# A change to a kernel

A Trainium2 kernel in Tile. Each change is traced through the code before it is run; then its result is given, and at the end why.

## The inputs

From the reference program:

~~~python
D_MODEL = 1024
BATCH = 1
SEQ = 512
DEPTH = 1
EPS = 1e-6
D_FF = 2816
FFN_RES_WEIGHT = 0.5
CONV_DIM = D_MODEL
CONV_K = 3
GLA_HEADS = 4
GLA_DK = D_MODEL // 2 // GLA_HEADS
GLA_DV = D_MODEL // GLA_HEADS
GLA_QK = GLA_HEADS * GLA_DK
GLA_V = GLA_HEADS * GLA_DV
GATE_RANK = 16
GATE_TAU = 16.0
CHUNK = 64
IN_SIZES = (CONV_DIM, CONV_DIM, CONV_DIM, GLA_QK, GLA_QK, GLA_V, GATE_RANK, GLA_V, D_MODEL, D_MODEL)
IN_COLS = sum(IN_SIZES)
SPLIT_POINTS = tuple(int(s) for s in np.cumsum(IN_SIZES)[:-1])
GRID_W = 64
NA_HEADS = 8
NA_HEAD_DIM = 64
NA_WIDTH = NA_HEADS * NA_HEAD_DIM
NA_ROWS = 8
NA_COLS = 16
RET_HEADS = 4
RET_QK_DIM = 64
RET_V_DIM = 2 * RET_QK_DIM
RET_QK_WIDTH = RET_HEADS * RET_QK_DIM
RET_V_WIDTH = RET_HEADS * RET_V_DIM
RET_CHUNK = 128
ROPE_BASE = 10000.0
MIX_WIDTH = NA_WIDTH + RET_V_WIDTH
IN_WIDTH = 3 * NA_WIDTH + 2 * RET_QK_WIDTH + 2 * RET_V_WIDTH
D_FF_2 = 4 * D_MODEL
NEG = -1e30
F32 = jnp.float32
_drawn_inputs = setup_inputs
def setup_inputs(seed=0):
    out = dict(first_inputs(seed))
    for name, value in second_inputs(seed + 1).items():
        if name != "x":
            out[name + "_2"] = value
    return out
def setup_inputs(seed=0):
    import zlib
    import numpy as np
    out = dict(_drawn_inputs(seed))
    spreads = {}
    factors = {'norm_ffn1_g': 3.689,
     'gate_b': 3.791,
     'gla_norm_g': 8.0,
     'norm_ffn2_g': 6.05,
     'na_rpb_2': 127.178,
     'ret_norm_gain_2': 18.836,
     'norm_mix_2': 3.119,
     'norm_mlp_2': 9.711,
     'norm_final_2': 19.085}
    for name, (base, spread) in spreads.items():
        noise = np.random.default_rng([zlib.crc32(name.encode()), seed]).standard_normal(out[name].shape)
        drawn = base * np.exp(spread * noise) if base else spread * noise
        out[name] = __import__('jax').numpy.asarray(drawn.astype(out[name].dtype))
    for name, factor in factors.items():
        out[name] = (out[name] * factor).astype(out[name].dtype)
    return out
~~~

## The kernel

This version passes the check below. Parts that the changes do not touch are left out, as marked.

~~~python
from collections import deque
from contextlib import ExitStack
import numpy as np
import concourse.bass as bass
import concourse.tile as tile
from concourse import mybir
from concourse._compat import with_exitstack
F32 = mybir.dt.float32
F32R = mybir.dt.float32r
I32 = mybir.dt.int32
AF = mybir.ActivationFunctionType
ALU = mybir.AluOpType
AX = mybir.AxisListType
P = 128
S = 512
D = 1024
KD = 8
DFF = 2816
KF = 22
DFF2 = 4096
# ... lines 21 to 31 stand in the diff
        self.tok, self.pre, self.box = tok, pre, box
        step = 2 if tok else 4
        self.chunks = [(k, min(step, kt - k)) for k in range(0, kt, step)]
def timeline(events):
    events = sorted(events, key=lambda e: e[0])
    now = 0
    for at, f in events:
        while now < at:
            now += 1
            yield
        f()
class Core:
    def __init__(self, ctx, tc):
        self.tc = tc
        nc = self.nc = tc.nc
        self.const = ctx.enter_context(tc.tile_pool(name="const", bufs=1))
        self.big = ctx.enter_context(tc.tile_pool(name="big", bufs=1))
        self.stat = ctx.enter_context(tc.tile_pool(name="stat", bufs=10))
        self.small = ctx.enter_context(tc.tile_pool(name="small", bufs=4))
        self.wp = ctx.enter_context(tc.tile_pool(name="wp", bufs=3))
        self.bias = ctx.enter_context(tc.tile_pool(name="bias", bufs=4))
        self.wr = ctx.enter_context(tc.tile_pool(name="wr", bufs=4))
        self.ps = ctx.enter_context(tc.tile_pool(name="ps", bufs=4, space=bass.MemoryType.PSUM))
# ... lines 55 to 61 left out
    def t(self, dt=F32, shape=(P, S)):
        s = self.free_slots.popleft()
        self.low = min(self.low, len(self.free_slots))
        a = self.big.tile(list(shape), dt, tag=f"s{s}", name=f"s{s}")
        self.slot_of[id(a)] = (s, a)
        return a
    def drop(self, *tiles):
        for a in tiles:
            s, _ = self.slot_of.pop(id(a))
            self.free_slots.append(s)
    def sm(self, n, tag, dt=F32):
        return self.small.tile([P, n], dt, tag=tag, name=tag)
    def acc(self):
        return self.ps.tile([P, S], F32, tag="acc", name="acc")
    def ma(self):
        return self.pm.tile([P, S], F32, tag="ma", name="ma")
# ... lines 78 to 84 left out
    def spawn(self, gen):
        self.side.append(gen)
# ... lines 87 to 90 left out
    def load(self, c):
# ... lines 92 to 98 left out
    def split_w(self, c, raw):
        g, k0, nk = c
        n = nk * (512 if g.tok else P * len(g.ops))
        hi = self.wp.tile([P, 1024], F32R, tag="hi", name="hi")
        lo = self.wp.tile([P, 1024], F32R, tag="lo", name="lo")
        self.nc.scalar.activation(hi[:, :n], raw[:, :n], AF.Copy)
        self.nc.vector.tensor_tensor(lo[:, :n], raw[:, :n], hi[:, :n].bitcast(F32), ALU.subtract)
        return hi, lo
    def run(self, load_x, split_x):
# ... lines 108 to 111 left out
        first = ((0,), (1,), (2, 3), (4, 5), (6, 7))
        for j, xs in enumerate(first):
            for m in xs:
                load_x(m)
            if j < 4:
                raws[j] = self.load(chunks[j])
        for j, xs in enumerate(first):
# ... lines 119 to 122 left out
            if j == 2:
                raws[4] = self.load(chunks[4])
        for i, (g, k0, nk) in enumerate(chunks):
            for j in range(i, i + 4):
                if j < len(chunks) and j not in raws:
                    raws[j] = self.load(chunks[j])
# ... lines 129 to 131 left out
            if k0 == 0:
# ... lines 133 to 135 left out
                g.acc = [self.acc() for _ in range(4 if g.tok else len(g.ops))]
            hi, lo = parts[i]
            for kk in range(nk):
                k = k0 + kk
                st, sp = k == 0, k == g.kt - 1
                if g.tok:
                    xh, xl = g.ops[0][k]
                    wh, wl = hi[:, kk * 512:kk * 512 + 512], lo[:, kk * 512:kk * 512 + 512]
                    for b in range(4):
                        a, l = xh[:, b * P:b * P + P], xl[:, b * P:b * P + P]
                        nc.tensor.matmul(g.acc[b], lhsT=a, rhs=wh, start=st, stop=False)
# ... lines 147 to 149 left out
                else:
                    for m, op in enumerate(g.ops):
# ... lines 152 to 155 left out
                        wh, wl = hi[:, o:o + P], lo[:, o:o + P]
                        nc.tensor.matmul(g.acc[m], lhsT=wh, rhs=xh, start=st, stop=False)
# ... lines 158 to 160 left out
            if k0 + nk == g.kt:
                self.done.append(g)
# ... lines 163 to 175 left out
    def col(self, name, m):
        c = GAIN[name] + m
        return self.cst[:, c:c + 1]
    def split(self, src, scale=None):
        nc = self.nc
        hi, lo = self.t(F32R), self.t(F32R)
        if scale is None:
            nc.scalar.activation(hi, src, AF.Copy)
            nc.vector.tensor_tensor(lo, src, hi.bitcast(F32), ALU.subtract)
        else:
            nc.scalar.activation(hi, src, AF.Copy, scale=scale)
            nc.vector.scalar_tensor_tensor(lo, src, scale, hi.bitcast(F32), ALU.mult, ALU.subtract)
        return hi, lo
    def square_sum(self, total, src, scale=1.0, eng=None):
        nc = self.nc
        if total is None:
            total = self.t()
            nc.scalar.activation(total, src, AF.Square, scale=scale)
            return total
        sq = self.t()
        nc.scalar.activation(sq, src, AF.Square, scale=scale)
        (eng or nc.gpsimd).tensor_tensor(total, total, sq, ALU.add)
        self.drop(sq)
        return total
    def rsqrt(self, y, m):
        v = self.nc.vector
        n = y.shape[1]
        i, a = self.sm(n, f"ni{n}", I32), self.sm(n, f"na{n}")
        v.tensor_scalar(i, m.bitcast(I32), 1, None, ALU.logical_shift_right)
        v.tensor_scalar(y.bitcast(I32), i, -1.0, MAGIC, ALU.mult, ALU.add)
        for _ in range(3):
            self.newton(y, m, a)
    def newton(self, y, m, a):
# ... lines 209 to 211 left out
        v.scalar_tensor_tensor(y, a, 1.5, y, ALU.add, ALU.mult)
# ... lines 213 to 216 left out
    def rows(self, y):
        ps = self.ma()
        for b in range(4):
            self.nc.tensor.transpose(ps[:, b * P:b * P + P], y[:, b:b + 1].to_broadcast([P, P]), self.ident)
        return ps
    def spread(self, y):
        r = self.t()
        self.nc.scalar.activation(r, self.rows(y), AF.Copy)
        return r
    def norm(self, box, totals, mode="plain"):
        for _ in range(4):
            yield
        ps = self.ma()
        for n, a in enumerate(totals):
            self.col_sums(ps, 4 * n, a)
        m = self.sm(4, "nm")
        y = self.sm(4, "ny")
        self.nc.vector.tensor_scalar(m, ps[:, 0:4], 1.0 / D, EPS, ALU.mult, ALU.add)
        if mode == "twice":
            m2 = self.sm(8, "nm2")
            self.nc.vector.tensor_scalar(m2[:, 0:4], ps[:, 4:8], 1.0 / D, None, ALU.mult)
        self.drop(*totals)
        self.rsqrt(y, m)
        box["y"] = y
        if mode == "twice":
            z = self.sm(4, "nz")
            v = self.nc.vector
            v.tensor_tensor(m2[:, 4:8], m2[:, 0:4], y, ALU.mult)
            v.tensor_tensor(m2[:, 4:8], m2[:, 4:8], y, ALU.mult)
            m3 = self.sm(4, "nm")
            v.tensor_scalar(m3, m2[:, 4:8], 1.0, EPS, ALU.mult, ALU.add)
            self.rsqrt(z, m3)
            s = self.sm(4, "ns")
            v.tensor_tensor(s, z, y, ALU.mult)
            box["s"] = s
        for _ in range(6 if mode == "twice" else 3):
            yield
        if mode == "twice":
            box["S"] = self.spread(s)
# ... lines 256 to 263 stand in the diff
    v_.tensor_tensor(t, t, y, ALU.mult)
    v_.tensor_tensor(w2, t, t, ALU.mult)
    v_.tensor_scalar(u, w2, 1.0 / 19, 1.0 / 17, ALU.mult, ALU.add)
    for n in (15, 13, 11, 9, 7, 5, 3, 1):
        v_.tensor_tensor(u, u, w2, ALU.mult)
        v_.tensor_scalar(u, u, 1.0 / n, None, ALU.add)
    v_.tensor_tensor(u, u, t, ALU.mult)
# ... lines 271 to 277 stand in the diff
def plan_swiglu(c, w_gu, w_down, x, xs, box, gain, after):
    nc = c.nc
    h = {}
    def gate_up(j):
        def evac(ps):
            r = box["R"]
            s, u = c.t(), c.t()
            nc.vector.tensor_tensor(s, ps[0], r, ALU.mult)
            nc.scalar.activation(s, s, AF.Silu)
            nc.gpsimd.tensor_tensor(s, s, r, ALU.mult)
            nc.vector.tensor_tensor(u, ps[1], s, ALU.mult)
            h[j] = c.split(u)
            c.drop(s, u)
            if j == KF - 1:
                c.drop(r)
                for m in range(KD):
                    c.drop(*xs[m])
        return evac
    def down(g):
        def evac(ps):
            for i in range(2):
                m = 2 * g + i
                nc.vector.scalar_tensor_tensor(x[m], ps[i], 0.5, x[m], ALU.mult, ALU.add)
# ... lines 301 to 305 left out
    for j in range(KF):
        c.plan.append(Group(w_gu[j], KD, [xs, xs], gate_up(j), box=box))
    for g in range(4):
        c.plan.append(Group(w_down[g], KF, [h, h], down(g)))
class Final:
# ... lines 311 to 314 left out
    def __call__(self, m):
# ... lines 316 to 318 left out
        else:
            sq = c.t()
            nc.scalar.activation(sq, self.x[m], AF.Square)
            self.late.append(sq)
# ... lines 323 to 326 left out
    def close(self):
        c, nc, x = self.c, self.c.nc, self.x
        ps = c.ma()
# ... lines 330 to 335 left out
        m, y, a = c.sm(4, "nm"), c.sm(4, "ny"), c.sm(4, "na4")
        nc.vector.tensor_scalar(m, ps[:, 0:4], 1.0 / D, EPS, ALU.mult, ALU.add)
# ... lines 338 to 342 left out
        nc.scalar.activation(rs, r, AF.Copy)
# ... lines 344 to 352 left out
    def __init__(self, c, x, gain, mode="plain"):
        self.c, self.x, self.gain, self.mode = c, x, gain, mode
# ... lines 355 to 363 left out
    def sums(self, m, eng=None):
# ... lines 365 to 370 left out
def plan_mixer(c, w, w_v, w_glr, x, src, gwu, after):
    nc = c.nc
    xs, box = src.xs, src.box
    q, k, v, on, cs, os_, m1, ms, cf = {}, {}, {}, {}, {}, {}, {}, {}, {}
    gl = {}
    B64 = lambda a: a.rearrange("p (n c) -> p n c", c=64)
    wide = lambda a: a.unsqueeze(2).to_broadcast([P, 8, 64])
    def qk(g):
        def evac(ps):
            for i in range(2):
                dst, j, scale = (q, 2 * g + i, P ** -0.5) if g < 2 else (k, 2 * g - 4 + i, 1.0)
                dst[j] = c.t()
                nc.vector.scalar_tensor_tensor(dst[j], ps[i], scale, box["R"], ALU.mult, ALU.mult)
# ... lines 384 to 387 left out
    def values(g):
        def evac(ps):
            for b in range(4):
                v[b, g] = c.t()
                nc.scalar.activation(v[b, g], ps[b], AF.Copy, scale=box["y"][:, b:b + 1])
# ... lines 393 to 395 left out
    def gla():
        v_, a_, p_ = nc.vector, nc.scalar, nc.gpsimd
        one = c.ones[:, 0:1]
        units = [(h, pr) for h in range(4) for pr in range(4)]
        st, live, prep, o = {}, {}, {}, {}
        ysum = c.sm(16, "gm")
        def prep1(h):
            ps = c.ma()
            nc.tensor.matmul(ps, lhsT=gwu[:, h * P:h * P + P], rhs=gl["lr"][0:16, :], start=True, stop=True)
            z, e = c.t(), c.t()
            gb = c.cst[:, C_GB + h:C_GB + h + 1]
            a_.activation(e, ps, AF.Abs, bias=gb)
            v_.tensor_scalar(z, ps, gb, 0.0, ALU.add, ALU.min)
            a_.activation(e, e, AF.Exp, scale=-1.0)
            a_.activation(e, e, AF.Ln, bias=one)
            prep[h] = (z, e)
        def prep2(h):
            z, b = prep[h]
            v_.tensor_tensor(z, z, b, ALU.subtract)
            v_.tensor_tensor_scan(b, c.reset, z, 0.0, ALU.mult, ALU.add)
# ... lines 416 to 419 left out
            a_.activation(ep, z, AF.Exp, scale=1.0 / 16)
            a_.activation(em, z, AF.Exp, scale=-1.0 / 16)
            f = c.sm(28, "gf")
            v_.tensor_copy(f[:, 0:8], ref)
            v_.tensor_tensor(
                f[:, 8:16].rearrange("p (r n) -> p r n", n=2), last.unsqueeze(2).to_broadcast([P, 4, 2]),
# ... lines 426 to 430 left out
            a_.activation(f, f, AF.Exp, scale=1.0 / 16)
            prep[h] = (ep, em, z, b, f)
        def prep3(h):
            ep, em, ks, qi, f = prep[h]
            p_.tensor_tensor(ep, ep, q[h], ALU.mult)
# ... lines 436 to 441 left out
            four = lambda a: a.unsqueeze(2).to_broadcast([P, 4, 64])
# ... lines 443 to 445 left out
            prep[h] = (ep, em, ks, qi, cr, f)
            st[h, 0] = None
            o[h] = (c.t(), c.t())
        def part_a(h, pr):
            qr, kr, ks, qi, cr, f = prep[h]
            s, n = slice(pr * P, pr * P + P), 64 * pr
            ps = c.ma()
            nc.tensor.matmul(ps[:, 0:P], lhsT=kr[:, s], rhs=qr[:, s], start=True, stop=True)
            nc.tensor.matmul(ps[0:64, 64:P], lhsT=cr[:, n:n + 64], rhs=cr[:, 256 + n:320 + n], start=True, stop=True)
            nc.tensor.transpose(ps[:, P:2 * P], ks[:, s], c.ident)
            sc = c.sct[pr % 2]
            kt = c.t(shape=(P, P))
            a_.activation(kt, ps[:, P:2 * P], AF.Copy)
            v_.copy_predicated(sc, c.mask, ps[:, 0:P])
            live[h, pr] = (sc, kt)
        def part_b(h, pr):
            sc, kt = live[h, pr]
            if pr < 3:
                f = prep[h][5]
                vo = 256 * (h % 2)
                ps = c.ma()
                nc.tensor.matmul(ps[:, 0:256], lhsT=kt, rhs=v[pr, h // 2][:, vo:vo + 256], start=True, stop=True)
                new = st[h, pr + 1] = c.t(shape=(P, 256))
                if pr == 0:
                    v_.tensor_copy(new, ps[:, 0:256])
                else:
                    v_.scalar_tensor_tensor(new, st[h, pr], f[:, 24 + pr:25 + pr], ps[:, 0:256], ALU.mult, ALU.add)
            c.drop(kt)
        def part_c(h, pr):
            sc, kt = live.pop((h, pr))
            qi = prep[h][3]
            vv = v[pr, h // 2]
            ps = c.ma()
            s = st.pop((h, pr))
            for d in range(2):
                vo = 256 * (h % 2) + P * d
                out = ps[:, P * d:P * d + P]
                nc.tensor.matmul(out, lhsT=vv[:, vo:vo + P], rhs=sc, start=True, stop=s is None)
                if s is not None:
                    nc.tensor.matmul(
                        out, lhsT=s[:, P * d:P * d + P], rhs=qi[:, pr * P:pr * P + P], start=False, stop=True
                    )
            for d in range(2):
                a_.activation(o[h][d][:, pr * P:pr * P + P], ps[:, P * d:P * d + P], AF.Copy)
            if s is not None:
                c.drop(s)
            if pr == 3:
                c.drop(*prep[h][:5])
        def head_sum(h):
            tot = c.square_sum(None, o[h][0])
            live[h] = c.square_sum(tot, o[h][1])
        def head_mean(h):
            pt = c.ma()
            tot = live.pop(h)
            c.col_sums(pt, 0, tot)
            c.drop(tot)
            v_.tensor_scalar(ysum[:, 4 * h:4 * h + 4], pt[:, 0:4], 1.0 / 256, EPS, ALU.mult, ALU.add)
        def head_roots():
            live["y"] = c.sm(16, "gy")
            c.rsqrt(live["y"], ysum)
# ... lines 506 to 509 left out
        def head_scale(h):
            r = c.spread(live["y"][:, 4 * h:4 * h + 4])
# ... lines 512 to 517 left out
        ev = []
        step = 4
        for h in range(4):
            t0 = 17 + 4 * step * h
            ev += [(t0 - 16, lambda h=h: prep1(h)), (t0 - 12, lambda h=h: prep2(h)), (t0 - 8, lambda h=h: prep3(h))]
            for pr in range(4):
                t = t0 + step * pr
                ev += [
                    (t, lambda h=h, pr=pr: part_a(h, pr)),
                    (t + 3, lambda h=h, pr=pr: part_b(h, pr)),
                    (t + 8, lambda h=h, pr=pr: part_c(h, pr)),
                ]
            t = t0 + 4 * step + 6
            ev += [(t, lambda h=h: head_sum(h)), (t + 5, lambda h=h: head_mean(h))]
        t += 7
        ev += [(t, head_roots), (62, c.log_decay)]
        for h in range(4):
            ev.append((t + 4 + 2 * h, lambda h=h: head_scale(h)))
        return timeline(ev)
    def conv(m):
        def evac(ps):
# ... lines 539 to 544 left out
            nc.vector.scalar_tensor_tensor(y[:, 1:], a[:, :-1], c.col("cw1", m), y[:, 1:], ALU.mult, ALU.add)
            nc.vector.scalar_tensor_tensor(y[:, 2:], a[:, :-2], c.col("cw0", m), y[:, 2:], ALU.mult, ALU.add)
# ... lines 547 to 582 left out
    def merge_gla(j):
        def evac(ps):
# ... lines 585 to 588 left out
            nc.gpsimd.tensor_tensor(s, s, m1[j], ALU.add)
# ... lines 590 to 596 left out
    def proj(g):
        def evac(ps):
            for i in range(2):
                m = 2 * g + i
                nc.vector.tensor_tensor(x[m], ps[i], x[m], ALU.add)
# ... lines 602 to 607 left out
    for g in range(4):
        c.plan.append(Group(w[next(it)], KD, [xs, xs], qk(g), box=box))
    c.plan.append(Group(w_glr, KD, [xs], glr))
    for g in range(2):
        c.plan.append(Group(w_v[g], KD, [xs], values(g), tok=True))
    for g in range(4):
        c.plan.append(Group(w[next(it)], KD, [xs, xs], conv(2 * g)))
        c.plan.append(Group(w[next(it)], KD, [xs, xs], conv(2 * g + 1)))
        c.plan.append(Group(w[next(it)], KD, [xs, xs], conv_out(g)))
    for j in range(KD):
        c.plan.append(Group(w[next(it)], KD, [xs, cs], merge_conv(j)))
    for g in range(4):
        c.plan.append(Group(w[next(it)], KD, [xs, xs], gate_o(g)))
    for j in range(KD):
        c.plan.append(Group(w[next(it)], KD, [xs, os_], merge_gla(j)))
    for g in range(4):
        c.plan.append(Group(w[next(it)], KD, [ms, ms], proj(g)))
MIX_ORDER = (0, 4, 5, 6, 7, 1, 2, 3)
def plan_attention(c, w, w_rv, w_out, x, src, rpbw, dram, after):
    nc = c.nc
    xs, box = src.xs, src.box
    v_, a_, p_ = nc.vector, nc.scalar, nc.gpsimd
    nq, nk, nv, nvt, rr, rv, ms = {}, {}, {}, {}, {}, {}, {}
    st, dw, o, rg = {}, {}, {}, {}
    scaled = set()
    at = {m: i for i, m in enumerate(MIX_ORDER)}
    perm_n = lambda a: a.rearrange("p (r b c) -> p r b c", b=4, c=16)
    perm_p = lambda a: a.rearrange("p (b r c) -> p r b c", b=4, c=16)
    BAND = [0, 8, 24, 32]
    def new_x(m):
        v_.scalar_tensor_tensor(x[m], x[m], c.col("gf", m), box["R"], ALU.mult, ALU.mult)
# ... lines 639 to 670 stand in the diff
            sc = 1.0 if kind == "q" else 0.125
            v_.scalar_tensor_tensor(a, ps[0], sc, box["S"], ALU.mult, ALU.mult)
            v_.scalar_tensor_tensor(b, ps[1], sc, box["S"], ALU.mult, ALU.mult)
            t = c.t()
            cos, sin = st["cos"], st["sin"]
            def first():
                p_.tensor_tensor(t, a, cos, ALU.mult)
                p_.tensor_tensor(u, b, sin, ALU.mult)
            def second():
                v_.tensor_tensor(t, t, u, ALU.subtract)
                p_.tensor_tensor(a, a, sin, ALU.mult)
# ... lines 682 to 692 stand in the diff
            st[kind] = c.spawn(timeline([(0, first), (3, second), (6, third)]))
        return evac
    def ret_values(ps):
        for b in range(4):
            rv[b] = c.t()
            a_.activation(rv[b], ps[b], AF.Copy, scale=box["s"][:, b:b + 1])
        for n in ("dist", "q", "k"):
# ... lines 700 to 734 stand in the diff
        def spreads(h):
            ps = c.ma()
            c.col_sums(ps, 0, sq[h])
            c.drop(sq[h])
            v_.tensor_scalar(sums[:, 4 * h:4 * h + 4], ps[:, 0:4], 1.0 / P, EPS, ALU.mult, ALU.add)
        def roots():
            st["y"] = c.sm(16, "gy")
# ... lines 742 to 748 stand in the diff
            c.drop(r)
            scaled.add(h)
# ... lines 751 to 762 stand in the diff
        return timeline(ev)
    def close(h):
        if h in scaled and h in rg:
            def part():
                ms[at[4 + h]] = c.split(rg[h])
                c.drop(rg[h], o[h])
            p_.tensor_tensor(rg[h], rg[h], o[h], ALU.mult)
            c.spawn(timeline([(2, part)]))
    def ret_gate(g):
        def evac(ps):
            for i in range(2):
                h = 2 * g + i
                rg[h] = c.t()
                v_.tensor_tensor(rg[h], ps[i], box["S"], ALU.mult)
                a_.activation(rg[h], rg[h], AF.Silu)
            if g == 1:
                c.drop(box["S"])
                for m in range(KD):
# ... lines 781 to 784 left out
    def heads(kind):
        def evac(ps):
            for i, (dst, j) in enumerate(kind):
                n, r = perm_n(ps[i]), perm_n(box["S"])
                if dst is nq:
                    nq[j] = c.t()
                    v_.tensor_tensor(perm_p(nq[j]), n, r, ALU.mult)
                elif dst is nk:
                    nk[j] = c.t()
                    v_.tensor_tensor(nk[j], ps[i], box["S"], ALU.mult)
# ... lines 795 to 800 left out
                        v_.tensor_tensor(d, rows(ps[i], b), rows(box["S"], b), ALU.mult)
            if (len(nq), len(nvt)) == (1, 4):
                st["na"] = c.spawn(attend())
            if new_left:
                for _ in range(2):
                    new_x(new_left.pop(0))
        return evac
    new_left = list(range(KD))
    def attend():
        units = [(2 * j + i, p) for j in range(4) for p in range(2) for i in range(2)]
        nc.scalar.preload_act_table_set("natural_log_exp_and_others")
        live, bias, out = {}, {}, {}
# ... lines 813 to 819 left out
        def mask_bias(h):
            b = bias[h].rearrange("p (d r c) -> p d r c", d=3, c=32)
            m = c.nmask.rearrange("p (d c) -> p d c", c=32).unsqueeze(2).to_broadcast([P, 3, 8, 32])
            p_.tensor_tensor(b, b, m, ALU.add)
        def values(half, b):
            ps = c.ma()
            for i in range(2):
                for j in range(2):
                    o = 256 * (b % 2) + P * i
                    nc.tensor.transpose(
                        ps[:, 256 * i + P * j:256 * i + P * j + P], nvt[2 * half + j, b // 2][:, o:o + P], c.ident
                    )
            nv[b, half] = c.t()
            a_.activation(nv[b, half], ps, AF.Copy)
            if b % 2:
                c.drop(nvt[2 * half, b // 2], nvt[2 * half + 1, b // 2])
        def part_a(h, p):
            j, r = h // 2, slice(64 * (h % 2), 64 * (h % 2) + 64)
            ps = c.ma()
            keys = nk[j][r].rearrange("p (r c) -> p r c", c=64)
            for i in range(2):
                b = 2 * p + i
                nc.tensor.matmul(
                    ps[:, 256 * i:256 * i + 256], lhsT=nq[j][r, b * P:b * P + P], rhs=keys[:, :, BAND[b]:BAND[b] + 32],
                    start=True, stop=True,
                )
            e = c.t()
            mx, sm = (c.stat.tile([P, 2], F32, tag=n, name=n) for n in ("mx", "sm"))
            v_.scalar_tensor_tensor(e, ps, 0.125, bias[h][:, 256 * p:256 * p + 512], ALU.mult, ALU.add)
            v_.tensor_reduce(mx, e.rearrange("p (b k) -> p b k", b=2), AX.X, ALU.max, negate=True)
            for i in range(2):
                w = e[:, 256 * i:256 * i + 256]
                a_.activation(w, w, AF.Exp, bias=mx[:, i:i + 1], accum_out=sm[:, i:i + 1])
            live[h, p] = (e, sm)
            if p and h % 2:
                c.drop(nq[j], nk[j])
        def part_b(h, p):
            e, sm = live[h, p]
            v_.reciprocal(sm, sm)
            ps = c.ma()
            for i in range(4):
                nc.tensor.transpose(ps[:, i * P:i * P + P], e[:, i * P:i * P + P], c.ident)
            a_.activation(e, ps, AF.Copy)
        def part_c(h, p):
            e, sm = live.pop((h, p))
            j, d = h // 2, 64 * (h % 2)
            if (h % 2, p) == (0, 0):
                out[j] = c.t()
            ps = c.ma()
            for i in range(2):
                for k in range(2):
                    o = 256 * k + 64 * (h % 4)
                    nc.tensor.matmul(
                        ps[:, 64 * i:64 * i + 64], lhsT=e[:, 256 * i + P * k:256 * i + P * k + P],
                        rhs=nv[2 * p + i, h // 4][:, o:o + 64], start=k == 0, stop=k == 1,
                    )
            c.drop(e)
            v_.tensor_tensor(
                out[j][:, 256 * p:256 * p + 256].rearrange("p (b n) -> p b n", b=2)[:, :, d:d + 64],
                ps[:, 0:P].rearrange("p (b n) -> p b n", b=2), sm.unsqueeze(2).to_broadcast([P, 2, 64]), ALU.mult,
            )
        def part_d(j):
            ps = c.ma()
            for b in range(4):
                nc.tensor.transpose(ps[:, b * P:b * P + P], out[j][:, b * P:b * P + P], c.ident)
            hi, lo = c.t(F32R), c.t(F32R)
            a_.activation(perm_n(hi), perm_p(ps), AF.Copy)
            v_.tensor_tensor(perm_n(lo), perm_p(ps), perm_n(hi.bitcast(F32)), ALU.subtract)
            ms[at[j]] = (hi, lo)
# ... lines 889 to 892 left out
        ev = [(0, lambda: load_bias(0)), (1, lambda: load_bias(1))]
        for b in range(4):
            ev += [(b, lambda b=b: values(0, b)), (NA_HALF + b, lambda b=b: values(1, b))]
        for i, (h, p) in enumerate(units):
            t = NA_FIRST + int(NA_STEP * i)
            if p == 0:
                ev.append((t - 4, lambda h=h: mask_bias(h)))
                if h + 2 < 8:
                    ev.append((t, lambda h=h: load_bias(h + 2)))
            ev += [
                (t, lambda h=h, p=p: part_a(h, p)), (t + 4, lambda h=h, p=p: part_b(h, p)),
                (t + 7, lambda h=h, p=p: part_c(h, p)),
            ]
            if h % 2 and p:
                ev.append((t + 11, lambda h=h: part_d(h // 2)))
        return timeline(ev)
    def proj(g):
        def evac(ps):
            for i in range(2):
                m = 2 * g + i
                v_.tensor_tensor(x[m], ps[i], x[m], ALU.add)
# ... lines 914 to 919 left out
    def begin():
        st["dist"] = c.spawn(distances())
    c.plan.append(Group(w[0], KD, x2, rotary("q"), pre=begin, box=box))
    c.plan.append(Group(w[1], KD, x2, rotary("k"), box=box))
    c.plan.append(Group(w_rv, KD, [xs], ret_values, tok=True))
    kinds = [[(nq, 0), (nk, 0)], [(nvt, 0), (nvt, 1)], [(nq, 1), (nk, 1)], [(nq, 2), (nk, 2)], [(nvt, 2), (nvt, 3)], [(nq, 3), (nk, 3)]]
    for i, kind in enumerate(kinds):
        c.plan.append(Group(w[2 + i], KD, x2, heads(kind)))
    for g in range(2):
        c.plan.append(Group(w[8 + g], KD, x2, ret_gate(g)))
    for g in range(4):
        c.plan.append(Group(w_out[g], KD, [ms, ms], proj(g)))
def plan_mlp(c, w_up, w_down, x, src, after):
# ... lines 933 to 935 left out
    for half in range(2):
        h = {}
        def up(g, h=h, half=half):
# ... lines 939 to 950 left out
        def down(g, h=h, half=half):
            def evac(ps):
                for i in range(2):
                    m = 2 * g + i
                    nc.vector.tensor_tensor(x[m], ps[i], x[m], ALU.add)
# ... lines 956 to 959 left out
                        after(m)
            return evac
        for g in range(HT // 2):
            c.plan.append(Group(w_up[half * (HT // 2) + g], KD, [xs, xs], up(g), box=box))
        for g in range(4):
            c.plan.append(Group(w_down[4 * half + g], HT, [h, h], down(g)))
@with_exitstack
def layers_kernel(
    ctx: ExitStack, tc: tile.TileContext, xt, cst, ident, mask, nmask, gwu, rpbw, cos, sin, dist,
    f1_gu, f1_dn, mix_w, mix_v, mix_glr, f2_gu, f2_dn, at_w, at_rv, at_out, up, dn, out,
):
    nc = tc.nc
    ctx.enter_context(tc.manual_schedule())
    c = Core(ctx, tc)
    c.cst = c.const.tile([P, C_N], F32, name="cst")
    c.ident = c.const.tile([P, P], F32, name="ident")
    c.ones = c.const.tile([P, P], F32, name="ones")
    c.mask = c.const.tile([P, P], I32, name="mask")
# ... lines 978 to 985 stand in the diff
    nc.scalar.preload_act_table(AF.Silu)
    nc.sync.dma_start(out=c.cst, in_=cst)
    x = {m: c.t() for m in range(KD)}
    nc.vector.memset(c.ones, 1.0)
    nc.gpsimd.memset(c.reset, 1.0)
    nc.gpsimd.memset(c.reset.rearrange("p (n c) -> p n c", c=P)[:, :, 0:1], 0.0)
    for t in c.sct:
        nc.gpsimd.memset(t, 0.0)
    nc.vector.tensor_tensor(c.gfm, c.cst[:, GAIN["gf"]:GAIN["gf"] + 8], c.cst[:, GAIN["gm2"]:GAIN["gm2"] + 8], ALU.mult)
    n1 = Next(c, x, "g1")
    n1.box["gen"] = c.spawn(timeline([(m // 2 + 1, lambda m=m: n1.sums(m, nc.vector)) for m in range(KD)]))
    n2 = Next(c, x, "gm")
    plan_swiglu(c, f1_gu, f1_dn, x, n1.xs, n1.box, "gm", n2)
    n3 = Next(c, x, "g3")
    plan_mixer(c, mix_w, mix_v, mix_glr, x, n2, gw, n3)
    n4 = Next(c, x, "gf", "twice")
    plan_swiglu(c, f2_gu, f2_dn, x, n3.xs, n3.box, "gf", n4)
    n5 = Next(c, x, "gp")
    plan_attention(
        c, at_w, at_rv, at_out, x, n4, rpbw, {"cos": cos, "sin": sin, "dist": dist}, n5
    )
    fin = Final(c, x, out)
    plan_mlp(c, up, dn, x, n5, fin)
    def load_x(m):
        nc.sync.dma_start(out=x[m], in_=xt[m])
        if m == KD - 1:
            for t, src in ((c.ident, ident), (c.mask, mask), (c.nmask, nmask), (gw, gwu)):
                nc.sync.dma_start(out=t, in_=src)
    warm = c.ma()
    for _ in range(8):
        nc.tensor.matmul(warm[:, 0:P], lhsT=c.ones, rhs=c.ones, start=True, stop=True)
    c.run(load_x, n1.divide)
    fin.close()
def _pack(w, cols, wide=256, rows=None):
    k = w.shape[0] // P
    g = len(cols) // wide
    return np.ascontiguousarray(w[:, cols].reshape(k, P, g, wide).transpose(2, 1, 0, 3))
def _tiles(*starts):
    return np.concatenate([np.arange(s, s + P) for s in starts])
def _layout(i):
    f = {n: np.asarray(a) for n, a in i.items()}
    col8 = lambda a: a.reshape(-1, P).T
    a = {}
    a["xt"] = f["x"][0].T.reshape(KD, P, S)
    dec = np.concatenate([f["ret_decay_fwd_2"][0], f["ret_decay_bwd_2"][0]])
    a["cst"] = np.concatenate(
        [col8(v) for v in (
# ... lines 1033 to 1039 stand in the diff
    cols = np.arange(64)
    start = np.clip(cols - 8, 0, 48)
    nm = np.zeros((P, 3, 32), np.float32)
    for n, (b, band) in enumerate(((0, 0), (1, 8), (3, 32))):
        for qc in range(16):
            kc = band + np.arange(32)
            s = start[b * 16 + qc]
            nm[qc::16, n, (kc < s) | (kc >= s + 16)] = -1e30
    a["nmask"] = nm.reshape(P, 96)
    a["gwu"] = f["gate_w_up"][0]
    rpb = f["na_rpb_2"][0]
    wide = np.zeros((8, 15, 80), np.float32)
    wide[:, :, 16:47] = rpb
    win = np.zeros((16, 8, 3, 15, 32), np.float32)
    for qc in range(16):
        for n in range(3):
            o = 16 + 15 - 8 * n - qc
            win[qc, :, n] = wide[:, :, o:o + 32]
    a["rpbw"] = win.reshape(16, 8, 3, 480)
    inv = np.float32(1) / (np.float32(10000) ** (np.arange(0, 64, 2, dtype=np.float32) / np.float32(64)))
# ... lines 1060 to 1066 stand in the diff
        a[f"f{n}_dn"] = _pack(f[f"ffn{n}_w_down"][0], np.arange(D))
    w = f["w_in"][0]
    cb, cc, cu, q, k, v, lr, r, ga, gb = np.cumsum([0, D, D, D, 512, 512, D, 16, D, D]).tolist()
    parts = [_pack(w, np.concatenate([np.arange(q, q + 512), np.arange(k, k + 512)]))]
    for m in range(0, KD, 2):
        parts.append(_pack(w, _tiles(
            cc + m * P, cu + m * P, cc + m * P + P, cu + m * P + P, cb + m * P, cb + m * P + P)))
    def pairs(start, other):
        two = np.concatenate([w[:, start:start + D], other], axis=1)
        return _pack(two, np.concatenate([_tiles(j * P, D + j * P) for j in range(KD)]))
    parts.append(pairs(ga, f["w_out_conv"][0]))
    parts.append(_pack(w, np.arange(r, r + D)))
    parts.append(pairs(gb, f["w_out_gla"][0]))
    parts.append(_pack(f["w_o"][0], np.arange(D)))
    a["mix_w"] = np.concatenate(parts)
    a["mix_v"] = _pack(w, np.arange(v, v + D), 512)
    lrw = np.zeros((D, P), np.float32)
    lrw[:, :16] = w[:, lr:lr + 16]
    a["mix_glr"] = _pack(lrw, np.arange(P), P)[0]
    w = f["w_in_2"][0]
    rot = np.concatenate([np.arange(h * 64 + o, h * 64 + o + 32) for o in (0, 32) for h in range(4)])
    heads = _tiles(0, 512, 1024, 1152, 128, 640, 256, 768, 1280, 1408, 384, 896)
    a["at_w"] = _pack(w, np.concatenate([1536 + rot, 1792 + rot, heads, np.arange(2560, 3072)]))
    a["at_rv"] = _pack(w, np.arange(2048, 2560), 512)[0]
    a["at_out"] = _pack(f["w_out_2"][0], np.arange(D))[:, :, list(MIX_ORDER)]
    a["up"] = _pack(f["w_up_2"][0], np.arange(DFF2))
    wd = f["w_down_2"][0]
    a["dn"] = np.concatenate([_pack(wd[:DFF2 // 2], np.arange(D)), _pack(wd[DFF2 // 2:], np.arange(D))])
    return {n: np.ascontiguousarray(v) for n, v in a.items()}
_INS = [
    "xt", "cst", "ident", "mask", "nmask", "gwu", "rpbw", "cos", "sin", "dist", "f1_gu", "f1_dn", "mix_w",
    "mix_v", "mix_glr", "f2_gu", "f2_dn", "at_w", "at_rv", "at_out", "up", "dn",
]
_OUT = ((KD, P, S), "float32")
def kernel(**inputs):
# ... lines 1102 to 1106 left out
    for name in _INS:
        arr = laid[name]
        arrays[f"in_{name}_dram"] = arr
        args.append(nc.dram_tensor(f"in_{name}_dram", arr.shape, mybir.dt.from_np(arr.dtype), kind="ExternalInput").ap())
    args.append(nc.dram_tensor("out_0_dram", _OUT[0], mybir.dt.from_np(np.dtype(_OUT[1])), kind="ExternalOutput").ap())
# ... lines 1112 to 1114 left out
    return np.ascontiguousarray(r.results[0]["out_0_dram"].reshape(D, S).T)[None]
~~~

## The check

Each version is built for the chip and then run in the instruction-level simulator with its race detector on. The run must end, and the outputs must be finite and agree with the reference within bounds. A version can fail by a data race, a semaphore race, a deadlock, NaN or inf, wrong values, a read of memory that it has not written, or a refusal by the build. The simulator fills memory that was never written with NaN and refuses most reads of bytes that still belong to an earlier tile. Tile gives a tile its slot at its first write; tiles of one tag take their slots in the order in which the code first writes them, while other ready work may be reordered; a deadlock over slots is found when the kernel is built.

## Change 1, to the kernel above

~~~diff
--- before.py
+++ after.py
@@ -21,11 +21,11 @@
 EPS = 1e-6
 MAGIC = float(0x5F3759DF)
 NSLOT = 72
-RET_STEP, NA_FIRST, NA_STEP, NA_HALF = 1.5, 6, 2.25, 25
+RET_FIRST, RET_STEP, NA_FIRST, NA_STEP, NA_HALF = 6, 4, 6, 2.25, 25
 GAIN = {
     n: i * 8 for i, n in enumerate(["g1", "gm", "g3", "gf", "gm2", "gp", "gl", "gn", "cw0", "cw1", "cw2"])
 }
-C_GB, C_RG, C_DEC, C_N = 88, 92, 96, 104
+C_GB, C_RG, C_DEC, C_N = 88, 92, 96, 108
 class Group:
     def __init__(self, w, kt, ops, evac, tok=False, pre=None, box=None):
         self.w, self.kt, self.ops, self.evac = w, kt, ops, evac
@@ -256,8 +256,8 @@
         box["R"] = self.spread(y)
 def log_decay(c):
     v_, a_ = c.nc.vector, c.nc.scalar
-    z = c.cst[:, C_DEC:C_DEC + 8]
-    y, w2, t, u = (c.sm(8, f"lg{i}") for i in range(4))
+    z = c.cst[:, C_DEC:C_DEC + 12]
+    y, w2, t, u = (c.sm(12, f"lg{i}") for i in range(4))
     a_.activation(y, z, AF.Exp)
     v_.tensor_scalar(t, y, -1.0, 2.0, ALU.mult, ALU.add)
     v_.reciprocal(t, t)
@@ -271,7 +271,7 @@
     v_.tensor_scalar(c.lg, u, -2.0, None, ALU.mult)
     v_.tensor_scalar(t, y, -1.0, 1.0, ALU.mult, ALU.add)
     a_.activation(w2, t, AF.Ln)
-    near = c.sm(8, "lgi", I32)
+    near = c.sm(12, "lgi", I32)
     v_.tensor_scalar(near, y, 0.5, None, ALU.is_gt)
     v_.copy_predicated(c.lg, near, w2)
     v_.tensor_scalar(c.nlg, c.lg, -1.0, None, ALU.mult)
@@ -639,32 +639,27 @@
         if m == KD - 1:
             c.drop(box["R"])
     def distances():
-        d = {}
         lg = c.lg
         def load():
-            st["cos"], st["sin"] = c.t(), c.t()
+            st["cos"], st["sin"], st["pos"] = c.t(), c.t(), c.t()
             nc.sync.dma_start(out=st["cos"], in_=dram["cos"])
             nc.sync.dma_start(out=st["sin"], in_=dram["sin"])
-            d[0], d[1] = c.t(), c.t()
-            nc.sync.dma_start(out=d[0], in_=dram["dist"][:, 0:512])
-            nc.sync.dma_start(out=d[1], in_=dram["dist"][:, 384:896])
+            nc.sync.dma_start(out=st["pos"][:, 0:384], in_=dram["dist"])
             nc.scalar.preload_act_table_set("natural_log_exp_and_others")
-        def terms(h, i):
-            u, e = c.t(), c.t()
-            a_.activation(u, d[i], AF.Relu, scale=c.nlg[:, h:h + 1])
-            a_.activation(e, d[i], AF.Relu, scale=lg[:, 4 + h:5 + h])
-            p_.tensor_tensor(e, e, u, ALU.add)
-            c.drop(u)
-            dw[h, i] = e
-        def expo(h, i):
-            a_.activation(dw[h, i], dw[h, i], AF.Exp, scale=-1.0)
-            if (h, i) == (3, 1):
-                c.drop(d[0], d[1])
-        ev = [(0, load)]
-        for n in range(8):
-            h, i = divmod(n, 2)
-            ev += [(4 + 3 * n, lambda h=h, i=i: terms(h, i)), (8 + 3 * n, lambda h=h, i=i: expo(h, i))]
-        return timeline(ev)
+        def terms(h):
+            e, d = c.t(), st["pos"][:, 256:384]
+            a_.activation(e[:, 0:256], st["pos"][:, 0:256], AF.Exp, scale=lg[:, 8 + h:9 + h])
+            a_.activation(e[:, 256:384], d, AF.Relu, scale=c.nlg[:, h:h + 1])
+            a_.activation(e[:, 384:512], d, AF.Relu, scale=lg[:, 4 + h:5 + h])
+            p_.tensor_tensor(e[:, 256:384], e[:, 256:384], e[:, 384:512], ALU.add)
+            dw[h] = e
+        def expo():
+            for h in range(4):
+                a_.activation(dw[h][:, 256:384], dw[h][:, 256:384], AF.Exp, scale=-1.0)
+            st["g"] = c.sm(4, "gd")
+            a_.activation(st["g"], lg[:, 8:12], AF.Exp, scale=float(P))
+            c.drop(st["pos"])
+        return timeline([(0, load), (16, expo)] + [(4 + 2 * h, lambda h=h: terms(h)) for h in range(4)])
     def rotary(kind):
         def evac(ps):
             a, b, u = c.t(), c.t(), c.t()
@@ -682,11 +677,11 @@
                 p_.tensor_tensor(b, b, cos, ALU.mult)
             def third():
                 v_.tensor_tensor(a, a, b, ALU.add)
-                dst = rr[kind] = [c.t(), c.t()]
+                rr[kind] = [c.t() for _ in range(4)]
                 for h in range(4):
-                    d, r = dst[h // 2], 64 * (h % 2)
-                    nc.sync.dma_start(out=d[r:r + 32, :], in_=t[32 * h:32 * h + 32, :])
-                    nc.sync.dma_start(out=d[r + 32:r + 64, :], in_=a[32 * h:32 * h + 32, :])
+                    for r in (0, 64):
+                        nc.sync.dma_start(out=rr[kind][h][r:r + 32, :], in_=t[32 * h:32 * h + 32, :])
+                        nc.sync.dma_start(out=rr[kind][h][r + 32:r + 64, :], in_=a[32 * h:32 * h + 32, :])
                 c.drop(t, a, b, u)
                 if kind == "k":
                     c.drop(cos, sin)
@@ -700,35 +695,62 @@
             c.finish(st[n])
         st["ret"] = c.spawn(retain())
     def retain():
-        sds, sq = {}, {}
+        sq, live, state = {}, {}, {}
         sums = c.sm(16, "gm")
-        def part_a(h, j):
-            r = slice(64 * (h % 2), 64 * (h % 2) + 64)
+        lo, hi = slice(0, 64), slice(64, P)
+        each = lambda a: a.rearrange("p (n c) -> p n c", n=4)
+        all4 = lambda a: a.unsqueeze(1).to_broadcast([P, 4, P])
+        def prep(h):
+            q, k, w = rr["q"][h], rr["k"][h], dw[h]
+            qx, kz = c.t(), c.t()
+            p_.tensor_tensor(each(kz), each(k), all4(w[:, 128:256]), ALU.mult)
+            p_.tensor_tensor(each(qx), each(q), all4(w[:, 0:128]), ALU.mult)
+            live[h] = (qx, kz)
+        def part_a(h):
+            q, k, w = rr["q"][h], rr["k"][h], dw[h]
+            qx, kz = live[h]
+            ps, pt = c.ma(), c.ma()
+            for n in range(4):
+                s = slice(n * P, n * P + P)
+                nc.tensor.matmul(ps[:, s], lhsT=k[lo, s], rhs=q[lo, s], start=True, stop=True)
+            for n in range(4):
+                s = slice(n * P, n * P + P)
+                nc.tensor.transpose(pt[:, s], kz[:, s], c.ident)
+            sd, kt = c.t(), c.t()
+            v_.tensor_tensor(each(sd), each(ps), all4(w[:, 256:384]), ALU.mult)
+            a_.activation(kt, pt, AF.Copy)
+            c.drop(q, k, kz, w)
+            live[h] = (qx, sd, kt)
+        def part_b(h):
+            qx, sd, kt = live[h]
             ps = c.ma()
-            nc.tensor.matmul(ps, lhsT=rr["k"][h // 2][r, j * P:j * P + P], rhs=rr["q"][h // 2][r, :], start=True, stop=True)
-            sd = c.t()
-            lo, hi = dw[h, 0], dw[h, 1]
-            n = j * P
-            if j < 3:
-                v_.tensor_tensor(sd[:, n:], ps[:, n:], hi[:, 0:512 - n], ALU.mult)
-            if j == 3:
-                v_.tensor_tensor(sd, ps, lo, ALU.mult)
-            elif j:
-                v_.tensor_tensor(sd[:, 0:n], ps[:, 0:n], lo[:, 384 - n:384], ALU.mult)
-            sds[h, j] = sd
-            if j == 3:
-                c.drop(lo, hi)
+            v = lambda n: slice(n * P, n * P + P)
+            for n in range(4):
+                nc.tensor.matmul(ps[:, v(n)], lhsT=kt[:, v(n)], rhs=rv[n][:, h * P:h * P + P], start=True, stop=True)
+            z = state[h] = c.t()
+            p_.memset(z[lo, v(0)], 0.0)
+            p_.memset(z[hi, v(3)], 0.0)
+            g = st["g"][:, h:h + 1]
+            a_.activation(z[lo, v(1)], ps[lo, v(0)], AF.Copy)
+            a_.activation(z[hi, v(2)], ps[hi, v(3)], AF.Copy)
+            for n in (1, 2):
+                for r, new, old, kv in ((lo, n + 1, n, n), (hi, 2 - n, 3 - n, 3 - n)):
+                    v_.scalar_tensor_tensor(z[r, v(new)], z[r, v(old)], g[r], ps[r, v(kv)], ALU.mult, ALU.add)
+            c.drop(kt)
         def centre(b):
             m = c.sm(4, "nm")
             r = rv[b].rearrange("p (h e) -> p h e", h=4)
             v_.tensor_reduce(m, r, AX.X, ALU.add, negate=True)
             v_.scalar_tensor_tensor(r, m.unsqueeze(2).to_broadcast([P, 4, P]), 1.0 / P, r, ALU.mult, ALU.add)
-        def part_b(h):
+        def part_c(h):
+            qx, sd, kt = live.pop(h)
+            z = state.pop(h)
             ps = c.ma()
-            for j in range(4):
-                sd = sds.pop((h, j))
-                nc.tensor.matmul(ps, lhsT=rv[j][:, h * P:h * P + P], rhs=sd, start=j == 0, stop=j == 3)
-                c.drop(sd)
+            for n in range(4):
+                s = slice(n * P, n * P + P)
+                nc.tensor.matmul(ps[:, s], lhsT=rv[n][:, h * P:h * P + P], rhs=sd[:, s], start=True, stop=False)
+                nc.tensor.matmul(ps[:, s], lhsT=z[:, s], rhs=qx[:, s], start=False, stop=True)
+            c.drop(qx, sd, z)
             o[h] = c.t()
             a_.activation(o[h], ps, AF.Copy)
             sq[h] = c.square_sum(None, o[h])
@@ -742,7 +764,6 @@
             c.rsqrt(st["y"], sums)
             for b in range(4):
                 c.drop(rv[b])
-            c.drop(*rr["q"], *rr["k"])
         def scale(h):
             r = c.spread(st["y"][:, 4 * h:4 * h + 4])
             v_.scalar_tensor_tensor(o[h], o[h], c.cst[:, C_RG + h:C_RG + h + 1], r, ALU.mult, ALU.mult)
@@ -751,12 +772,13 @@
             close(h)
         ev = []
         for h in range(4):
-            for j in range(4):
-                t = int(RET_STEP * (4 * h + j))
-                ev.append((t, lambda h=h, j=j: part_a(h, j)))
-            ev += [(t + 5, lambda h=h: part_b(h)), (t + 9, lambda h=h: spreads(h))]
+            t = RET_FIRST + RET_STEP * h
+            ev += [
+                (t, lambda h=h: prep(h)), (t + 4, lambda h=h: part_a(h)), (t + 7, lambda h=h: part_b(h)),
+                (t + 10, lambda h=h: part_c(h)), (t + 14, lambda h=h: spreads(h)),
+            ]
         ev += [(b, lambda b=b: centre(b)) for b in range(4)]
-        t += 10
+        t += 15
         ev.append((t, roots))
         for h in range(4):
             ev.append((t + 4 + 2 * h, lambda h=h: scale(h)))
@@ -978,8 +1000,8 @@
     c.nmask = c.const.tile([P, 96], F32, name="nmask")
     c.sct = [c.const.tile([P, P], F32, name=f"sct{i}") for i in range(2)]
     c.gfm = c.const.tile([P, 8], F32, name="gfm")
-    c.lg = c.const.tile([P, 8], F32, name="lg")
-    c.nlg = c.const.tile([P, 8], F32, name="nlg")
+    c.lg = c.const.tile([P, 12], F32, name="lg")
+    c.nlg = c.const.tile([P, 12], F32, name="nlg")
     c.log_decay = lambda: log_decay(c)
     c.reset = c.const.tile([P, S], F32, name="reset")
     gw = c.const.tile([16, S], F32, name="gw")
@@ -1033,7 +1055,7 @@
             f["norm_ffn1_g"], f["norm_mix_g"], f["norm_ffn2_g"], f["final_norm_g"], f["norm_mix_2"],
             f["norm_mlp_2"], f["gla_norm_g"], f["norm_final_2"], f["conv_w"][0, 0], f["conv_w"][0, 1],
             f["conv_w"][0, 2], f["gate_b"], f["ret_norm_gain_2"],
-        )] + [np.broadcast_to(dec, (P, 8))], axis=1)
+        )] + [np.broadcast_to(dec, (P, 8)), np.repeat(dec.reshape(2, 4), P // 2, axis=0)], axis=1)
     t = np.arange(P)
     a["ident"] = np.eye(P, dtype=np.float32)
     a["mask"] = (t[:, None] <= t[None]).astype(np.int32)
@@ -1060,7 +1082,10 @@
     ang = np.arange(S, dtype=np.float32)[:, None] * inv[None]
     a["cos"] = np.tile(np.cos(ang).T, (4, 1))
     a["sin"] = np.tile(np.sin(ang).T, (4, 1))
-    a["dist"] = (np.arange(896)[None] - 384 - t[:, None]).astype(np.float32)
+    up, down = np.broadcast_to(t, (64, P)), np.broadcast_to(P - 1 - t, (64, P))
+    two = lambda first, second: np.concatenate([first, second])
+    a["dist"] = np.concatenate(
+        [two(up + 1, down + 1), two(down, up), t[None] - t[:, None]], axis=1).astype(np.float32)
     gu = np.concatenate([_tiles(j * P, DFF + j * P) for j in range(KF)])
     for n in (1, 2):
         a[f"f{n}_gu"] = _pack(f[f"ffn{n}_w_gu"][0], gu)
~~~

### Trace

1. The hunks in order.
 - Constants: `RET_FIRST` 6, `RET_STEP` 4, `C_N` 104 to 108.
 - `log_decay`: 8 columns become 12 (tags `lg0`..`lg3`, `lgi`).
 - `distances`: one position tile, four `dw` tiles instead of eight, and a new `st["g"]` (tag `gd`).
 - `rotary`: four `rr` tiles per kind, each holding a head twice.
 - `retain`: quadratic form replaced by chunks of 128 with a state (`prep`, `part_a`, `part_b`, `part_c`); `roots` no longer drops `rr`; new event times.
 - `c.lg`, `c.nlg`: 12 columns.
 - `_layout`: four extra `cst` columns and a `dist` of width 384.

2. Widths of the decay data. The `cst` pieces before `dec` end at column 96, `dec` gives 8, and `np.repeat(dec.reshape(2, 4), 64, axis=0)` gives [128, 4], so 108 columns match `C_N`. In columns 8..11, partitions 0..63 hold the forward decays and 64..127 the backward ones. `z = c.cst[:, C_DEC:C_DEC + 12]` is 96..107, in range. `y`, `w2`, `t`, `u`, `near`, `c.lg` and `c.nlg` are all [P, 12]. Closed.

3. The position table. Its pieces are `two(up + 1, down + 1)`, `two(down, up)` and `t[None] - t[:, None]`, each [128, 128], together [128, 384], which matches `st["pos"][:, 0:384]`. Columns 384..511 stay unwritten; are they read? `terms` reads only 0:256 and 256:384. In `e`, column blocks 0:256, 256:384 and 384:512 are each written before the Pool add reads the last two. Closed.

4. Are the weights those of the old form?
 - Forward: the query factor is exp(lg_f·(t+1)) and the key factor exp(lg_f·(127−j)). Their sum is 128+t−j, the distance from the previous chunk.
 - Backward: 128−t and j add to 128+j−t, the distance to the next chunk.
 - Diagonal: e = relu(−lg_f·d) + relu(lg_b·d), then exp(−e), with d = query column minus key row. This is the old formula, and d = 0 gives 1.
 - `st["g"]` is exp(128·lg) per partition half.
 All exponents are non-positive when the decay is below 1. The weights agree.

5. Timing of `distances`: load 0, terms 4, 6, 8, 10, expo 16. `ret_values` calls `c.finish(st[n])` for "dist", "q" and "k" before it spawns `retain`, so `dw`, `st["g"]` and `rr` exist under the names read. `pos` is dropped in `expo`, after its last read at 10. Closed.

6. `third`: for head 0, `t[0:32]` goes to rows 0:32 and 64:96, `a[0:32]` to 32:64 and 96:128; head 3 takes rows 96:128 of the sources. All 128 partitions of each tile are written. `c.drop(t, a, b, u)` follows the DMAs in the code, so reuse waits for their reads. The Trainium skill's page on DMA says that a DMA's full completion count is what shows its data has landed; Tile emits that wait for `prep`'s reads.

7. `prep` and `part_a`. `all4(w[:, 128:256])` is [P, 4, 128] beside `each(k)`; all operands are SBUF, legal for GpSimd. The score matmuls take `k[lo, s]` and `q[lo, s]`, K = 64, into [key, query] columns of one bank. Could four `start=True` writes disturb each other? The skill's PSUM page says that `first_mm` clears bits over the bank and not data, and each group is a single matmul, so the data stands. All four use the same row tile. The transposes fill `pt`, a separate tile. `sd` has one PSUM input and one SBUF input. `c.drop(q, k, kz, w)` is late enough: `part_b` and `part_c` read none of them.

8. `part_b`. `kt` is [key, d] and `rv[n][:, h*P:h*P+P]` is [key, e], so `ps` holds KV_n as [d, e]. Is every block of `z` written before it is read?
 - lo: block 0 memset; block 1 = KV_0; n=1: block 2 = g·block 1 + KV_1; n=2: block 3 = g·block 2 + KV_2.
 - hi: block 3 memset; block 2 = KV_3; n=1: (new 1, old 2, kv 2); n=2: (new 0, old 1, kv 1).
 All eight half-blocks are covered, with the right neighbours. Operands start at partition 0 or 64 together with `g[r]`, and only one tensor is in PSUM. The Pool memsets touch SBUF alone. ScalarE and VectorE both read the bank; Tile serialises a same-bank pair.

9. `part_c`. Each n issues `start=True, stop=False` with `rv[n]` and `sd`, then `start=False` with `z` and `qx`. The next n's clear comes after group n has had both matmuls, so no open sum loses its bits. The result is [e, query], as before. `rv` is centred at ticks 0..3; the first `part_b` is at 13. Closed.

10. Ticks. Head h has prep 6+4h, part_a 10+4h, part_b 13+4h, part_c 16+4h, spreads 20+4h. Head 0: 6, 10, 13, 16, 20. Head 2: 14, 18, 21, 24, 28. Head 3: 18, 22, 25, 28, 32. `t` is 18, so `roots` is at 33 after the last `spreads`, and `scale` runs at 37..43. Formerly roots stood at 22+10 = 32, with the last scale at 42. One tick of delay; six `heads` groups and two `ret_gate` groups lie between `retain` and `proj`. The scheduler's tick lines are left out.

11. Slots. At the start of `retain` both versions hold 16 of these tiles: 8 `rr` + 4 `dw` + 4 `rv` now, 4 + 8 + 4 before. Now: tick 6 gives 18; `part_a(0)` briefly 20, then 16; `prep(1)` 18; tick 14 briefly 20; tick 16 about 17. Before, at tick 9, seven `sd` tiles with two `dw` gone made 21. The peak does not grow, and `rr` is now freed early. In `third` for "k", with x 8, splits 16, S and R 2, cos/sin 2, `dw` 4, `rr` 8 and temporaries 4, the count is 44 of 72.

12. PSUM slots. `part_a` takes two `ma` tiles, written in the order taken; `ps` is freed by VectorE and `pt` by ScalarE, each issued in the same function. The size of `pm` is left out, but `part_a` finishes without a later tile being needed, provided it has two slots, so no cycle appears.

13. SBUF space, near the limit, in bytes per partition. big 72·2048 = 147456; wp 3·8192 = 24576; wr taken as 4·4096 = 16384 (its shape is left out); bias 4·3072 = 12288 (768 columns read); const 7600; small with the tags seen 4·752 = 3008; stat 160. The sum is 211472. The skill's SBUF page gives about 208 KiB usable. With every tile rounded up to 32 bytes, const is 7648, small 3840 and stat 640, in all 212832. It only just fits in that case; hidden small tags could change that, so this remains a residual risk.

14. Weighing. No wrong index, unwritten read, unordered access or illegal operand was found. The riskiest new access is the read of `z[:, s]` in `part_c`, closed by the two memsets, the two copies and the recurrence `(lo, n + 1, n, n), (hi, 2 - n, 3 - n, 3 - n)`, which cover all blocks. The remaining doubts are the tight SBUF total and the hidden tick lines. The forecast is a pass.

Verdict before the run: it passes the check (chance of passing: 83 in 100).

### Result

The version passed the check.

## Why change 1 passed

A near version failed with a data race:

~~~text
PsumBankConflict: PSUM bank conflict (core 0): PE WRITE(ma_9214) and the earlier PE WRITE(ma_9214) both use PSUM bank 5, partitions 0-31, and nothing orders them: the earlier instruction is PE instruction #5784 and engine PE is only synchronized with PE instructions through #5756. PSUM collision: two Tensor Engine matmuls from different row tiles (stationary operands at SBUF partitions 64 and 0, tiling mode 64x128) write the same PSUM bank quadrant (partitions 0-127 and 0-127) without ordering. The PE array runs different row tiles of one tiling mode concurrently; on trn2 this is NRT error 1004 (PSUM_COLLISION) at 4 or more fp32 columns per matmul and silently wrong sums at 1-2 columns.
[cut]
~~~

From that version to this one:

~~~diff
--- before.py
+++ after.py
@@ -22,5 +22,5 @@
 MAGIC = float(0x5F3759DF)
 NSLOT = 72
-RET_STEP, NA_FIRST, NA_STEP, NA_HALF = 4, 6, 2.25, 25
+RET_FIRST, RET_STEP, NA_FIRST, NA_STEP, NA_HALF = 6, 4, 6, 2.25, 25
 GAIN = {
     n: i * 8 for i, n in enumerate(["g1", "gm", "g3", "gf", "gm2", "gp", "gl", "gn", "cw0", "cw1", "cw2"])
@@ -729,4 +729,6 @@
                 nc.tensor.matmul(ps[:, v(n)], lhsT=kt[:, v(n)], rhs=rv[n][:, h * P:h * P + P], start=True, stop=True)
             z = state[h] = c.t()
+            p_.memset(z[lo, v(0)], 0.0)
+            p_.memset(z[hi, v(3)], 0.0)
             g = st["g"][:, h:h + 1]
             a_.activation(z[lo, v(1)], ps[lo, v(0)], AF.Copy)
@@ -747,7 +749,6 @@
             for n in range(4):
                 s = slice(n * P, n * P + P)
-                r = hi if n == 0 else lo if n == 3 else slice(0, P)
                 nc.tensor.matmul(ps[:, s], lhsT=rv[n][:, h * P:h * P + P], rhs=sd[:, s], start=True, stop=False)
-                nc.tensor.matmul(ps[:, s], lhsT=z[r, s], rhs=qx[r, s], start=False, stop=True)
+                nc.tensor.matmul(ps[:, s], lhsT=z[:, s], rhs=qx[:, s], start=False, stop=True)
             c.drop(qx, sd, z)
             o[h] = c.t()
@@ -772,5 +773,5 @@
         ev = []
         for h in range(4):
-            t = RET_STEP * h
+            t = RET_FIRST + RET_STEP * h
             ev += [
                 (t, lambda h=h: prep(h)), (t + 4, lambda h=h: part_a(h)), (t + 7, lambda h=h: part_b(h)),
~~~

The place most easily broken is `part_c`, where four column blocks of one `ps` tile are accumulated by matmuls that could have different row extents. The line that keeps it right is `nc.tensor.matmul(ps[:, s], lhsT=z[:, s], rhs=qx[:, s], start=False, stop=True)`: it contracts all 128 rows, as does the `rv[n]` matmul before it, so no row tiles differ. It may read full columns because `p_.memset(z[lo, v(0)], 0.0)` and `p_.memset(z[hi, v(3)], 0.0)` zero the two halves that have no neighbouring chunk.

The near version skipped those halves with `r = hi if n == 0 else lo if n == 3 else slice(0, P)`. Block 0 then loads 64 rows from partition 64 and block 3 loads 64 rows from partition 0, into the same tile. The message names exactly this: "stationary operands at SBUF partitions 64 and 0, tiling mode 64x128", both in `ma_9214`. The pair is likely blocks 0 and 3. Disjoint columns did not help, nor did the full-row matmuls issued between them.

The deciding rule stands in the message and in the Trainium skill's PSUM page: different row tiles of one tiling mode may not write one bank quadrant at the same time, and software must order them.

`part_a` is safe too, since every score matmul takes `k[lo, s]`.

On a chip. No chip run of this version is shown, and a pass in the simulator leaves that open.

The trace in hindsight. The forecast was right. Steps 8 and 9 carried the retention path: all eight half-blocks of `z` are written, and each sum is finished before the next clear. Step 9 tested the accumulate bits; the row-tile question was put in step 7 for the scores and not for `part_c`, where the near version broke.

Step 11 has a false count: "seven `sd` tiles with two `dw` gone made 21". At tick 9 `part_b` for head 0 runs before the third `part_a` of head 1, so at most six `sd` were live, and the total was 20. The new peak is also 20, so its conclusion stands.

Step 12 rests on the unseen size of `pm`, step 13 on the guessed `wr` shape, step 10 on unseen tick lines. The pass settles that these fit.

To carry over. When a change splits an accumulation into column blocks of one PSUM tile, compare the start partition and row count of every stationary operand writing that bank. Zeroing unused rows and contracting all 128 avoids mixed row tiles, provided every zeroed half is written first.
